# A change to a kernel

A Trainium2 kernel in Tile. Each change is traced through the code before it is run; then its result is given, and at the end why.

## The inputs

From the reference program:

~~~python
D_MODEL = 1024
BATCH = 1
SEQ = 256
DEPTH = 2
D_MIX = D_MODEL
HG_HEADS = 4
HG_DK = 128
HG_DV = 128
HG_W = HG_HEADS * HG_DV
HG_CHUNK = 64
NSA_HEADS = 8
NSA_KV_HEADS = 2
NSA_DH = 64
NSA_G = NSA_HEADS // NSA_KV_HEADS
NSA_W = NSA_HEADS * NSA_DH
KV_W = NSA_KV_HEADS * NSA_DH
CMP_BLOCK = 32
CMP_STRIDE = 16
CMP_HIDDEN = 128
SLC_BLOCK = 64
SLC_TOPK = 16
SLC_Q_BLOCK = 64
WINDOW = 512
Q_BLOCK = 128
FORCE_SCORE = 1e4
ROPE_THETA = 500000.0
ROPE_DIM = NSA_DH // 4
PLE_DIM = 256
RMS_EPS = 1e-6
IN_SPLITS = (HG_W,) * 5 + (NSA_W,) + (KV_W,) * 6 + (3 * NSA_HEADS, NSA_W)
IN_COLS = 5 * HG_W + NSA_W + 6 * KV_W + 3 * NSA_HEADS + NSA_W
N_EVEN = (DEPTH + 1) // 2
N_ODD = DEPTH // 2
LRU_WIDTH = D_MODEL // 2
LRU_HEADS = 8
LRU_HEAD_DIM = LRU_WIDTH // LRU_HEADS
LRU_CONV = 4
LRU_C = 8.0
LRU_MIN_RAD = 0.9
LRU_MAX_RAD = 0.999
SC_WIDTH = D_MODEL // 2
SC_CONV = 3
EVEN_IN = 2 * LRU_WIDTH + 3 * SC_WIDTH
SGU_WIDTH = D_MODEL // 2
SGU_HEADS = 8
CHUNK = 128
FOX_HEADS = 8
def setup_inputs(seed=0):
    out = dict(first_inputs(seed))
    for name, value in second_inputs(seed + 1).items():
        if name != "x":
            out[name + "_2"] = value
    return out
def setup_inputs(seed=0):
    import zlib
    import numpy as np
    out = dict(_drawn_inputs(seed))
    spreads = {}
    factors = {'hgrn_onorm_g': 4.602,
     'nsa_qnorm_g': 8.0,
     'nsa_knorm_g': 8.0,
     'cmp_pe': 4.902,
     'ple_norm_g': 5.378,
     'lru_ba_2': 8.0,
     'lru_bx_2': 5.257,
     'sgu_norm_2': 5.59,
     'fox_bf_2': 4.945,
     'sgu_b_2': 2.892}
    for name, (base, spread) in spreads.items():
        noise = np.random.default_rng([zlib.crc32(name.encode()), seed]).standard_normal(out[name].shape)
        drawn = base * np.exp(spread * noise) if base else spread * noise
        out[name] = __import__('jax').numpy.asarray(drawn.astype(out[name].dtype))
    for name, factor in factors.items():
        out[name] = (out[name] * factor).astype(out[name].dtype)
    return out
~~~

## The kernel

This version passes the check below. Parts that the changes do not touch are left out, as marked.

~~~python
import math
from contextlib import ExitStack
import numpy as np
import concourse.bass as bass
import concourse.tile as tile
from concourse import mybir
from concourse._compat import with_exitstack
F32 = mybir.dt.float32
F32R = mybir.dt.float32r
BF = mybir.dt.bfloat16
U8 = mybir.dt.uint8
AF = mybir.ActivationFunctionType
OP = mybir.AluOpType
AX = mybir.AxisListType.X
P = 128
T = 256
D = 1024
DEPTH = 2
DFF = 2816
NB = DFF // P
NCB = 15
NC = 16
EPS = 1e-6
NEG = -1e30
TINY = 1e-37
RAW, WB = 3, 5
PAIRS = [4 * g + j for j in range(4) for g in range(2)]
IN_GROUPS = [
# ... lines 29 to 40 left out
def _pack(w, groups):
    out, offs, at = [], {}, 0
    nk = w.shape[0] // P
    for name, pieces in groups:
        cols = np.concatenate([np.arange(a, a + n) for a, n in pieces])
        out.append(w[:, cols].reshape(nk, P, len(cols)).transpose(1, 0, 2).reshape(P, -1))
        offs[name] = (at, nk, len(cols))
        at += nk * len(cols)
    return np.concatenate(out, axis=1), offs
def _blocks(n, w=P, base=0):
    return [(f"{base}_{j}", [(base + j * w, w)]) for j in range(n)]
ODD_GROUPS = [("f", [(2560, 8)])] + [(f"q{j}", [(1024 + j * P, P)]) for j in range(4)] + \
    [(f"k{j}", [(1536 + j * P, P)]) for j in range(4)] + \
    [("v", [(2048, 512)]), ("g", [(512, 512)])] + [(f"u{j}", [(j * P, P)]) for j in range(4)]
EVEN_GROUPS = [(f"{n}{j}", [(b * 512 + j * P, P)]) for b, n in ((0, "xa"), (1, "ga")) for j in range(4)] + \
    [(f"{n}{j}", [(b * 512 + j * P, P)]) for j in range(4) for b, n in ((2, "cp"), (4, "vb"), (3, "bp"))]
UP_GROUPS = [(f"{n}{b}", [(o + b * P, P)]) for b in range(NB) for n, o in (("g", 0), ("v", DFF))]
DOWN_GROUPS = [("a", [(0, 512)]), ("b", [(512, 512)])]
def _consts():
    f = np.float32
    c = {}
    c["ident"] = np.eye(P, dtype=f)
    m = np.zeros((P, 9, P), f)
    for t in range(P):
        m[: t + 1, 0, t] = 1
        m[t + 1:, 8, t] = 1
        for lv in range(7):
# ... lines 68 to 71 left out
            else:
                m[t + 1:mid, 1 + lv, t] = 1
    c["lev"] = m.reshape(P, -1)
    lm = np.zeros((P, 7, 2, 64), f)
    for lv in range(7):
        w = 64 >> lv
        up = [t for t in range(P) if t % (2 * w) >= w]
        for n, t in enumerate(up):
            s0 = t // (2 * w) * 2 * w
            lm[s0:s0 + w, lv, :, n] = 1
    c["lmask"] = lm.reshape(P, -1)
    u = np.zeros((P, T), f)
    for s in range(P):
        u[s, s:] = 1
    c["cum"] = u
    c["causal"] = np.where(np.arange(P)[None, :] <= np.arange(P)[:, None], 0.0, NEG).astype(f)
    sel = np.zeros((P, 2, 64), f)
    for s in range(P):
        sel[s, s % 2, s // 2] = 1
    c["sel"] = sel.reshape(P, -1)
    inv = np.power(f(500000.0), -np.arange(0, 16, 2, dtype=f) / f(16)).astype(f)
    ang = (np.arange(T, dtype=f)[:, None] * inv[None, :]).astype(f)
    co, si = np.cos(ang).astype(f), np.sin(ang).astype(f)
    rope = np.stack([np.concatenate([co, co], 1), np.concatenate([-si, si], 1)], 1)
    c["rope"] = rope.reshape(2, P, 32).transpose(1, 0, 2).reshape(P, 64)
    end = np.arange(NCB) * 16 + 31
    ok = np.zeros((T, NC), bool)
    ok[:, :NCB] = end[None, :] <= np.arange(T)[:, None]
    ok = ok.reshape(2, P, NC).transpose(1, 0, 2)
    c["cmask"] = np.concatenate([np.where(ok, 0.0, NEG).astype(f).reshape(P, -1), ok.astype(f).reshape(P, -1)], 1)
    oh = np.zeros((P, 8, P), f)
    for h in range(8):
        oh[h, h] = -1
        oh[32 + h, h] = -1
    c["onehot"] = oh.reshape(P, -1)
    r = np.arange(P)
    c["bmask"] = np.concatenate([r[:, None] // 32 == np.arange(4), r[:, None] // NC % 2 == np.arange(2)], 1).astype(f)
    c["sel4"] = np.tile(np.eye(32, dtype=f), (4, 1))
    return c
def _host(i):
    a = {}
    a["x"] = i["x"].reshape(2, P, D)
    a["pT"] = i["p"].reshape(DEPTH, T, 2, P).transpose(0, 3, 2, 1).reshape(DEPTH, P, 2 * T)
    for l in range(DEPTH):
        a[f"win{l}"], offs = _pack(i["w_in"][l], IN_GROUPS)
        rows = np.concatenate([np.arange(512)] + [512 + n * 64 + np.arange(64) for n in PAIRS])
        a[f"wout{l}"], o2 = _pack(i["w_out"][l][rows], DOWN_GROUPS)
        a[f"wpg{l}"], _ = _pack(i["w_pg"][l], DOWN_GROUPS)
        a[f"wpp{l}"], opp = _pack(i["w_pp"][l], DOWN_GROUPS)
        a[f"up{l}"], oup = _pack(i["ffn_up_2"][l], UP_GROUPS)
        w = i["ffn_down_2"][l]
        a[f"down{l}"] = w.reshape(NB, P, D).transpose(1, 0, 2).reshape(P, -1)
    a["ein"], oev = _pack(i["mix0_w_in_2"][0], EVEN_GROUPS)
    a["eout"], _ = _pack(np.roll(i["mix0_w_out_2"][0], 512, axis=0), DOWN_GROUPS)
    a["oin"], ood = _pack(i["mix1_w_in_2"][0], ODD_GROUPS)
    a["oout"], _ = _pack(np.roll(i["mix1_w_out_2"][0], 512, axis=0), DOWN_GROUPS)
    offs = {"win": offs, "out": o2, "pp": opp, "up": oup, "ein": oev, "oin": ood}
    w1 = i["cmp_w1"].reshape(DEPTH, 2, 16, P, P)
    a["cw1"] = w1.transpose(0, 1, 3, 2, 4).reshape(DEPTH, 2, P, 16 * P)
    a["cw2"] = i["cmp_w2"].transpose(0, 2, 1, 3).reshape(DEPTH, P, 2 * 64)
    bd = np.zeros((P, 2, 4, P), np.float32)
    for n, name in enumerate(("lru_wa_2", "lru_wx_2")):
        w = i[name][0]
        for j in range(4):
            bd[:64, n, j, :64] = w[2 * j]
            bd[64:, n, j, 64:] = w[2 * j + 1]
    a["bd"] = bd.reshape(P, -1)
    a["ws"] = i["sgu_w_2"][0].transpose(2, 0, 1).reshape(P, 8 * P)
    cols, at, off = [], 0, {}
    def col(name, x):
        nonlocal at
        off[name] = at
        cols.append(x)
        at += x.shape[1]
    def ch(x):
        return x.reshape(-1, P).T
    col("onorm", i["hgrn_onorm_g"].T)
    pe = i["cmp_pe"].reshape(DEPTH, 2, 16, P).transpose(3, 0, 1, 2).reshape(P, -1)
    col("pe", pe)
    for k in range(4):
        col(f"lcw{k}", ch(i["lru_conv_w_2"][0, k]))
    col("lcb", ch(i["lru_conv_b_2"][0]))
    col("ba", ch(i["lru_ba_2"][0]))
    col("bx", ch(i["lru_bx_2"][0]))
    col("lam", ch(i["lru_lambda_2"][0]))
    for k in range(3):
        col(f"scw{k}", ch(i["sconv_w_2"][0, k]))
    col("scb", ch(i["sconv_b_2"][0]))
    col("bf", np.pad(i["fox_bf_2"].reshape(8, 1), ((0, P - 8), (0, 0))))
    for l in range(DEPTH):
        for k in range(3):
# ... lines 163 to 172 left out
    ):
        off[name] = at
        rows.append(x.reshape(-1))
        at += x.size
    a["rowp"] = np.concatenate(rows)[None, :]
    offs["row"] = off
    a["lb"] = i["hgrn_lb"].reshape(1, -1)
    a["sgub"] = i["sgu_b_2"][0]
    a["sgun"] = i["sgu_norm_2"].reshape(1, -1)
    gn = np.concatenate([i["norm_g"], i["ple_norm_g"], i["mix0_norm_2"], i["mix1_norm_2"], i["ffn_norm_2"]], axis=0)
    a["gn"] = gn.reshape(-1, 8, P).transpose(2, 0, 1).reshape(P, -1)
    a["gfin"] = i["final_norm_2"].reshape(1, D)
    a["c_stage"] = np.concatenate([tab.pop("lev"), tab.pop("lmask")], axis=1)
    for k, v in tab.items():
        a["c_" + k] = v
    return {k: np.ascontiguousarray(v) for k, v in a.items()}, offs
@with_exitstack
def body(ctx: ExitStack, tc: tile.TileContext, a: dict, offs: dict, out: bass.AP):
    nc = tc.nc
    const = ctx.enter_context(tc.tile_pool(name="const", bufs=1))
    wp = ctx.enter_context(tc.tile_pool(name="wp", bufs=WB))
    xp = ctx.enter_context(tc.tile_pool(name="xp", bufs=2))
    wk = ctx.enter_context(tc.tile_pool(name="wk", bufs=1))
    sm = ctx.enter_context(tc.tile_pool(name="sm", bufs=6))
    pp = ctx.enter_context(tc.tile_pool(name="pp", bufs=1, space=bass.MemoryType.PSUM))
    BUFS = dict(t2=2, lf=4, kT=3, vh=2, pr=2, pts=2, gate=4, s4=4, s1=2, w8=2, kk=1, y=2, nz=2, kN=1, pw=1,
                sm=4, sn=2, ss=4, sr=4, R=2, sh=3, sa=6, sc=6, sf=4,
                acc=3, pA=2, pM=1, pB=1, pC=1)
    def s1(name, dt=F32, tag="s1"):
        return wk.tile([P, 256], dt, tag=tag, name=name, bufs=BUFS[tag])
    def s2(name, dt=F32, tag="t2"):
        return wk.tile([P, 512], dt, tag=tag, name=name, bufs=BUFS[tag])
    def s4(name, dt=F32, tag="s4"):
        return wk.tile([P, 1024], dt, tag=tag, name=name, bufs=BUFS[tag])
    def small(name, n=8, tag="sm"):
        return sm.tile([P, 32], F32, tag=tag, name=name, bufs=BUFS[tag])[:, :n]
    def ps_(name, tag):
        return pp.tile([P, 512], F32, tag=tag, name=name, bufs=BUFS[tag])
    def pacc(name):
        return ps_(name, "acc")
    def dma(o, i):
        nc.sync.dma_start(o, i)
    V, A, G, PE = nc.vector, nc.scalar, nc.gpsimd, nc.tensor
    def act(o, i, f, **kw):
        A.activation(o, i, f, **kw)
    def tt(o, x, y, op):
        V.tensor_tensor(o, x, y, op=op)
    def bc(ap, n):
        return ap.unsqueeze(2).to_broadcast([ap.shape[0], ap.shape[1], n])
    def bm(ap, n):
        return ap.unsqueeze(1).to_broadcast([ap.shape[0], n, ap.shape[1]])
    h = [const.tile([P, D], F32, name=f"h{H}") for H in range(2)]
    gn = const.tile([P, a["gn"].shape[1]], F32, name="gn")
    ident = const.tile([P, P], F32, name="ident")
    dma(ident, a["c_ident"])
    def load_x(H, c):
        dma(h[H][:, c * 512:(c + 1) * 512], a["x"][H][:, c * 512:(c + 1) * 512])
    def rowb(t, name):
        ap = a[name]
        dma(t, bass.AP(tensor=ap.tensor, offset=ap.offset, ap=[[0, P], [1, ap.shape[1]]]))
    lev = const.tile([P, 9 * P], F32R, name="lev")
    lmask = const.tile([P, 7 * P + 4 * P], U8, name="lmask")
    causal = const.tile([P, T], BF, name="causal")
    identb = const.tile([P, P], BF, name="identb")
    cmaskb = const.tile([P, 2, NC], BF, name="cmaskb")
    colp = const.tile([P, a["colp"].shape[1]], F32, name="colp")
    def view(name, *shape):
        o, n = offs["col"]["c_" + name], math.prod(shape)
        ap = colp[:, o:o + n]
        return ap if len(shape) == 1 else ap.rearrange("p (a b) -> p a b", a=shape[0])
    cum, sel, rope = view("cum", T), view("sel", 2, 64), view("rope", 2, 32)
    cmask, bmask, sel4 = view("cmask", 4, NC), view("bmask", 6), view("sel4", 32)
    rowp = const.tile([P, a["rowp"].shape[1]], F32, name="rowp")
    lru = const.tile([P, 16], F32, name="lru")
    ones = const.tile([P, P], F32, name="ones")
    mh = const.tile([P, 8], F32, name="mh")
    lp = {}
    AT = [const.tile([P, 4, P], F32, name=f"AT{H}") for H in range(2)]
    def params():
        dma(colp, a["colp"])
        rowb(rowp, "rowp")
        V.tensor_copy(cmaskb, cmask[:, 0:2, :])
    def masks():
        t = wk.tile([P, 2048], F32, tag="w8", name="stage", bufs=BUFS["w8"])
        dma(t, a["c_stage"])
        act(lev, t[:, :9 * P], AF.Copy)
        V.tensor_copy(lmask[:, :7 * P], t[:, 9 * P:])
        t = s1("causraw")
        dma(t[:, :P], a["c_causal"])
        V.tensor_copy(causal[:, P:], t[:, :P])
        G.memset(causal[:, :P], 0.0)
        G.tensor_copy(lmask[:, 7 * P:].rearrange("p (h t) -> p h t", h=4), bm(ident, 4))
        G.tensor_copy(identb, ident)
        for H in range(2):
            G.memset(AT[H], 0.0)
    G.memset(mh, -0.5)
    G.memset(ones, 1.0)
    def cp(name, j=0, n=1):
        o = offs["col"][name] + j
        return colp[:, o:o + n]
    def wload(name, off, n):
        res = []
        for o in range(0, n, 1024):
            w = min(1024, n - o)
            raw = wp.tile([P, 1024], F32, tag="raw", name="raw", bufs=RAW)
            dma(raw[:, :w], a[name][:, off + o:off + o + w])
            hi = wp.tile([P, 1024], F32R, tag="whi", name="whi")
            lo = wp.tile([P, 1024], F32R, tag="wlo", name="wlo")
            act(hi[:, :w], raw[:, :w], AF.Copy)
            tt(lo[:, :w], raw[:, :w], hi[:, :w], OP.subtract)
            res.append((hi, lo))
        return res
    def wgroup(mat, tab, name, then=None):
        off, nk, n = offs[tab][name]
        per = min(nk, max(1, 1024 // n))
        res = []
        for k in range(0, nk, per):
            c = min(per, nk - k)
            (hi, lo), = wload(mat, off + k * n, c * n)
            res += [(hi[:, j * n:(j + 1) * n], lo[:, j * n:(j + 1) * n]) for j in range(c)]
            if then is not None:
                then(k)
        return res
    def mm(o, l, r, start=True, stop=True):
        PE.matmul(o, l, r, start=start, stop=stop)
    def mm3(o, l, r, start, stop):
        mm(o, l[0], r[0], start, False)
        mm(o, l[0], r[1], False, False)
        mm(o, l[1], r[0], False, stop)
    def xk(x, k, H=None):
        sl = slice(0, T) if H is None else slice(H * P, (H + 1) * P)
        return x[0][:, k, sl], x[1][:, k, sl]
    def proj_both(x, w, name, tag="acc", mid={}, late=False):
        ps = [ps_(f"{name}{H}", tag) for H in range(2)]
        n = len(w)
        for kh in range(2):
            ks = range(kh * n // 2, (kh + 1) * n // 2)
            ids = [(k, H) for H in range(2) for k in ks] if kh and late else [(k, H) for k in ks for H in range(2)]
            for k, H in ids:
                if H == 0 and k in mid:
                    mid[k]()
                mm3(ps[H][:, :w[k][0].shape[1]], xk(x, k, H), w[k], k == 0, k == n - 1)
        return ps
    def proj_fm(o, x, w, ks=range(8)):
        for k in ks:
            mm3(o, w[k], xk(x, k), k == 0, k == 7)
    def new_x(name):
        return (xp.tile([P, 8, T], F32R, tag="xhi", name=name + "hi"),
                xp.tile([P, 8, T], F32R, tag="xlo", name=name + "lo"))
    def split(o, k, sl, src):
        act(o[0][:, k, sl], src, AF.Copy)
        tt(o[1][:, k, sl], src, o[0][:, k, sl], OP.subtract)
    def to_x(x, H, src, gain):
        sl = slice(H * P, (H + 1) * P)
        ps = ps_("xT", "acc")
        for j in range(4):
            PE.transpose(ps[:, j * P:(j + 1) * P], src[:, j * P:(j + 1) * P], ident)
        p3 = ps.rearrange("p (k t) -> p k t", k=4)
        act(x[0][:, :4, sl], p3, AF.Identity, scale=gain)
        V.scalar_tensor_tensor(x[1][:, :4, sl], p3, gain, x[0][:, :4, sl], op0=OP.mult, op1=OP.subtract)
    def rpow(o, v):
        G.tensor_tensor(o, v, mh[:, :v.shape[1]], op=OP.pow)
    class Norm:
        def __init__(self, n, name):
            self.g = gn[:, 8 * n:8 * n + 8]
            self.x = new_x(name)
            self.ss = small("ss", 4, "ss")
            self.early, self.late = [], []
        def part(self, H, c):
            hc = h[H][:, c * 512:(c + 1) * 512]
            def turn():
                ps = ps_("xT", "acc")
                for j in range(4):
                    PE.transpose(ps[:, j * P:(j + 1) * P], hc[:, j * P:(j + 1) * P], ident)
                xs = [[t[:, 4 * c + j, H * P:(H + 1) * P] for j in range(4)] for t in self.x]
                for j in range(4):
                    act(xs[0][j], ps[:, j * P:(j + 1) * P], AF.Copy, scale=self.g[:, 4 * c + j:4 * c + j + 1])
                for j in range(4):
                    V.scalar_tensor_tensor(xs[1][j], ps[:, j * P:(j + 1) * P], self.g[:, 4 * c + j:4 * c + j + 1],
                                           xs[0][j], op0=OP.mult, op1=OP.subtract)
            def square():
                act(s2("jk"), hc, AF.Square, accum_out=self.ss[:, 2 * c + H:2 * c + H + 1])
            if c:
                self.late += [(turn, square)]
            else:
                turn()
                self.early.append(square)
        def turn(self, H):
            self.late[H][0]()
            if H == 0:
                return
            for sq in self.early + [sq for _, sq in self.late]:
                sq()
            v = small("v", 2, "sn")
            tt(v, self.ss[:, 0:2], self.ss[:, 2:4], OP.add)
            V.tensor_scalar(v, v, 1.0 / D, EPS, op0=OP.mult, op1=OP.add)
            r, half, neg = small("r", 2, "sr"), small("rh", 2, "sr"), small("rn", 2, "sr")
            rpow(r, v)
            V.tensor_scalar(half, r, 0.5, None, op0=OP.mult)
            V.tensor_scalar(neg, r, -1.0, None, op0=OP.mult)
            self.rs = [[t[:, H:H + 1] for t in (r, half, neg)] for H in range(2)]
        def turns(self):
            return {1: lambda: self.turn(0), 3: lambda: self.turn(1)}
        def rows(self):
            R = s1("R", tag="R")
            ps = ps_("R", "acc")
            for H in range(2):
                PE.transpose(ps[:, H * P:(H + 1) * P], self.rs[H][0].to_broadcast([P, P]), ident)
            V.tensor_copy(R, ps[:, :T])
            return R
    class Last:
        def __init__(self):
            self.o = []
            self.g = s4("gfin")
            rowb(self.g, "gfin")
            self.ss = [small("ss", 2, "ss") for H in range(2)]
        def part(self, H, c):
            cs = slice(c * 512, (c + 1) * 512)
            act(s2("jk", tag="t2"), h[H][:, cs], AF.Square, accum_out=self.ss[H][:, c:c + 1])
            o = s2("fin", tag="kT")
            tt(o, h[H][:, cs], self.g[:, cs], OP.mult)
            self.o.append(o)
            if c == 0:
                return
            v = small("v", 1, "sn")
            tt(v, self.ss[H][:, 0:1], self.ss[H][:, 1:2], OP.add)
            V.tensor_scalar(v, v, 1.0 / D, EPS, op0=OP.mult, op1=OP.add)
            r = small("r", 1, "sr")
            rpow(r, v)
            act(self.o[-2], self.o[-2], AF.Copy, scale=r)
            V.tensor_scalar(o, o, r, None, op0=OP.mult)
            for c in range(2):
                dma(out[H * P:(H + 1) * P, c * 512:(c + 1) * 512], self.o[c - 2])
    def add_h(H, c, ps):
        sl = slice(c * 512, (c + 1) * 512)
        tt(h[H][:, sl], ps, h[H][:, sl], OP.add)
    def out_proj(mat, y, after):
        for c, nm in enumerate(("a", "b")):
            w = wgroup(mat, "out", nm)
            pj = proj_both(y, w, "po", "pA" if c else "acc", late=c == 1)
            for H in range(2):
                add_h(H, c, pj[H])
                after(H, c)
    def head_rstd(ps, nh, width, scale, bias, tag="t2", st="sm", f=None):
        sq = s2("sq", tag=tag)
        n = nh * width
        act(sq[:, :n], ps, AF.Square, scale=1.0 if f is None else f)
        ss = small("hss", nh, st)
        V.tensor_reduce(ss, sq[:, :n].rearrange("p (h d) -> p h d", h=nh), axis=AX, op=OP.add)
        v = small("hv", nh, st)
        V.tensor_scalar(v, ss, scale, bias, op0=OP.mult, op1=OP.add)
        r = small("hr", nh, st)
        rpow(r, v)
# ... lines 426 to 428 left out
    def attention(H, q, k, pv, extra=None, gate=None):
# ... lines 430 to 432 left out
        nm = small("anm", 8, "sa")
        for part in range(8 // (2 * hb)):
            pt2 = []
            for par in range(2):
                ps = ps_("as", "pA")
                p3 = ps.rearrange("p (h s) -> p h s", h=hb)
                j0 = part * hb
                mm(p3, identb, bm(causal[:, (1 - H) * P:], hb), True, False)
                for j in range(hb):
                    n = 2 * (j0 + j) + par
                    if extra is not None:
                        extra(p3[:, j, :], n, nk)
                    mm(p3[:, j, :], q(n), k(n)[:, :nk], False, j == hb - 1)
                c = slice(par * 4 + j0, par * 4 + j0 + hb)
                V.tensor_reduce(nm[:, c], p3, axis=AX, op=OP.max, negate=True)
                pr = s2("pr", tag="pr")
                pr3 = pr.rearrange("p (h s) -> p h s", h=hb)
                for j in range(hb):
                    i = par * 4 + j0 + j
                    act(pr3[:, j, :], p3[:, j, :], AF.Exp, bias=nm[:, i:i + 1], accum_out=sums[:, i:i + 1])
                f = small("af", 4, "sf")[:, :hb]
                V.reciprocal(f, sums[:, c])
# ... lines 455 to 458 left out
                for j in range(hb):
                    for b in range(H + 1):
                        i = b * hb + j
                        PE.transpose(pt[:, i * P:(i + 1) * P], pr3[:, j, b * P:(b + 1) * P], ident)
                pts = s2("pts", tag="pts")
                V.tensor_copy(pts, pt)
                pt2.append(pts)
            pv(j0, hb, pt2)
    def v3(ap, n=8):
        return ap.rearrange("p (h d) -> p h d", h=n)
    def first_layer(l, nx, nxt, whf=None, lb=None, between=None, masks=lambda: None, then=lambda: None):
        win = lambda nm: wgroup(f"win{l}", "win", nm)
        ro = offs["row"]
        qg = rowp[:, ro["qg"] + l * 64:ro["qg"] + (l + 1) * 64]
# ... lines 473 to 479 left out
        masks()
        halves = lambda t: [t[:, :512], t[:, 512:]]
        F, e = s4("F"), s4("e")
        for H in range(2):
            act(halves(F)[H], pj[H], AF.Copy, scale=rs[H][0])
        act(e, F, AF.Abs)
        kk = s4("kk", tag="kk")
        if lb is None:
            act(e, e, AF.Exp, scale=-1.0)
            act(e, e, AF.Ln, bias=1.0)
            V.scalar_tensor_tensor(kk, F, 0.0, e, op0=OP.max, op1=OP.add)
            V.scalar_tensor_tensor(F, F, 0.0, e, op0=OP.min, op1=OP.subtract)
            act(kk, kk, AF.Exp, scale=-1.0)
        else:
# ... lines 494 to 507 left out
        for f in halves(F):
            lf = (s2("lfh", F32R, "lf"), s2("lfl", F32R, "lf"))
            act(lf[0], f, AF.Copy)
            tt(lf[1], f, lf[0], OP.subtract)
            lfs.append(lf)
        qT = s4("hqT").rearrange("p (j t) -> p j t", j=4)
# ... lines 514 to 522 left out
        for H in range(2):
            kv = s1("kv")
            act(kv, pj[H][:, :256], AF.Copy, scale=rs[H][0])
            for j in range(4):
                for par in range(2):
                    mm(kvp[par * 64:(par + 1) * 64, j, H * 64:(H + 1) * 64], kv[:, j * 64:(j + 1) * 64], sel[:, par, :])
        blks = blocks(l, kvp)
        kns = []
        for H in range(2):
# ... lines 532 to 540 left out
        w = win("hi")
        vh = []
        pj = proj_both(x, w, "hi")
        for H in range(2):
            ps = pj[H]
            v = s2("vh", tag="vh")
            act(v, ps, AF.Copy, scale=rs[H][0])
            vh.append(v)
        ks = []
        for kk in kks:
            pt = ps_("hkT", "pB")
            for n in range(4):
                PE.transpose(pt[:, n * P:(n + 1) * P], kk[:, n * P:(n + 1) * P], ident)
            kT = s2("hkT", tag="kT")
            V.tensor_copy(kT, pt)
# ... lines 556 to 558 left out
        for H, kn in enumerate(kns):
            pt = ps_("kT", "pB")
            for j in range(2):
                PE.transpose(pt[:, j * P:(j + 1) * P], kn[:, j * P:(j + 1) * P], ident)
            V.tensor_copy(kTn[:, :, H * P:(H + 1) * P], pt[:, :T].rearrange("p (j t) -> p j t", j=2))
        ys = [s2("y", tag="y") for H in range(2)]
        Ktop = s2("Ktop", tag="kT")
        for H in range(2):
            o = hgrn(H, lfs[H], ks[H], qT, vh, Ktop)
            r = head_rstd(o, 4, P, 16.0 / P, 16 * EPS, "pr", "sh")
            tt(v3(ys[H], 4), v3(o, 4), bc(r, P), OP.mult)
# ... lines 570 to 577 left out
        for H in range(2):
# ... lines 579 to 583 left out
            qr = s2("qr")
            act(qr, qn, AF.Copy)
            rope_heads(v3(qr), v3(qn), 8, H)
            for dst, src in ((qnT, qn), (qrT, qr)):
                pt = ps_("qT", "pB")
                for j in range(4):
                    PE.transpose(pt[:, j * P:(j + 1) * P], src[:, j * P:(j + 1) * P], ident)
                V.tensor_copy(dst[:, :, H * P:(H + 1) * P], pt.rearrange("p (j t) -> p j t", j=4))
        next(comp)
        for H in range(2):
            ps = pj[H]
            vv = s1("vv")
            act(vv, ps[:, :256], AF.Copy, scale=rs[H][0])
            g = sm.tile([P, 24], F32, tag="g24", name="g24", bufs=3)
            act(g, ps[:, 256:280], AF.Exp, scale=rs[H][2])
# ... lines 599 to 628 left out
        pT = s2("pT", tag="kT")
        dma(pT, a["pT"][l])
        px = tuple(s2(n, F32R, "kT") for n in ("pxh", "pxl"))
        act(px[0], pT, AF.Copy)
        tt(px[1], pT, px[0], OP.subtract)
        px = tuple(t.rearrange("p (k t) -> p k t", k=2) for t in px)
        pw = {}
        for c, nm in enumerate(("a", "b")):
            w = wgroup(f"wpp{l}", "pp", nm)
            pj = proj_both(px, w, "pp")
            for H in range(2):
                ps = pj[H]
                t = s2("pw", tag="lf")
                act(t, ps, AF.Copy, scale=0.5)
                pw[H, c] = t
        for H in range(2):
            to_x(y, H, ys[H], cp("onorm", l))
        for H in range(2):
# ... lines 647 to 653 left out
        nx = Norm(DEPTH + l, "xB")
        out_proj(f"wout{l}", y, nx.part)
        x = nx.x
        nb, nx = nx, nxt()
        for c, nm in enumerate(("a", "b")):
            w = wgroup(f"wpg{l}", "out", nm)
            pj = proj_both(x, w, "pg", "pA" if c else "acc", {} if c else nb.turns(), c == 1)
            for H in range(2):
# ... lines 662 to 665 left out
                tt(h[H][:, sl], t, h[H][:, sl], OP.add)
                nx.part(H, c)
        return nx
    def rope_heads(dst, src, nh, H):
        c, s = rope[:, H, :16], rope[:, H, 16:]
        tA = sm.tile([P, 8, 16], F32, tag="rA", name="rA", bufs=1)[:, :nh]
        tB = sm.tile([P, 8, 16], F32, tag="rB", name="rB", bufs=1)[:, :nh]
        tt(tA, src[:, :, :16], bm(c, nh), OP.mult)
        tt(tB[:, :, :8], src[:, :, 8:16], bm(s[:, :8], nh), OP.mult)
        tt(tB[:, :, 8:], src[:, :, :8], bm(s[:, 8:], nh), OP.mult)
        tt(dst[:, :, :16], tA, tB, OP.add)
    def blocks(l, kvp):
        res = []
        for n in range(2):
            blk = s2("blk", tag="gate").rearrange("p (j g c) -> p j g c", j=16, g=2)
            G.memset(blk[:, :, :, NCB:], 0.0)
            for g in range(2):
                src = kvp[:, 2 * n + g, :]
                src = bass.AP(tensor=src.tensor, offset=src.offset, ap=[src.ap[0], [1, 16], [8, NCB]])
                o = offs["col"]["pe"] + (l * 2 + n) * 16
                tt(blk[:, :, g, :NCB], src, bc(colp[:, o:o + 16], NCB), OP.add)
            res.append(blk.rearrange("p j g c -> p j (g c)"))
        return res
    def compress(l, blks, kg):
        hT = small("hT", 32, "sc")
        hv = small("hv", 32, "sc")
        w2 = wk.tile([P, 2, 64], F32, tag="cw2", name="cw2", bufs=1)
        dma(w2.rearrange("p a b -> p (a b)"), a["cw2"][l])
        hq = []
        for n in range(2):
            w1 = wk.tile([P, 2048], F32, tag="w8", name="cw1", bufs=BUFS["w8"])
# ... lines 697 to 714 left out
        sq = sm.tile([32, 64], F32, tag="ksq", name="ksq", bufs=1)
        ss = small("kss", 1, "sc")[:32]
        act(sq, pk, AF.Square, accum_out=ss)
# ... lines 718 to 721 left out
        kc = sm.tile([32, 2, 64], F32, tag="kc", name="kc", bufs=1)
# ... lines 723 to 728 left out
        VB = wk.tile([P, 2, 64], F32, tag="VB", name="VB", bufs=1)
# ... lines 730 to 733 left out
        kcT = wk.tile([P, 2, NC], F32, tag="kcT", name="kcT", bufs=1)
# ... lines 735 to 739 left out
    def hgrn(H, lf, kT, qT, vh, Ktop):
# ... lines 741 to 752 left out
        for hp in range(2):
            hs = slice(2 * hp, 2 * hp + 2)
            E = wk.tile([P, 8, 2, P], F32, tag="w8", name="E2", bufs=BUFS["w8"])
# ... lines 756 to 763 left out
            for lv in range(7):
                w = 64 >> lv
                X = E[:, lv0 + lv, :, :]
# ... lines 767 to 779 left out
            if H == 0:
                tt(Ktop[:, hp * 256:(hp + 1) * 256].rearrange("p (h t) -> p h t", h=2), E[:, tops], kT[:, hs], OP.mult)
                for i in range(2):
                    n = 2 * hp + i
                    mm(o[:, n * P:(n + 1) * P], AT[0][:, n, :], vh[0][:, n * P:(n + 1) * P])
            else:
                tt(E[:, tops], E[:, tops], q[:, hs], OP.mult)
                px = ps_("ptop", "pM")
                for i in range(2):
                    n = 2 * hp + i
                    mm(px[:, i * P:(i + 1) * P], Ktop[:, n * P:(n + 1) * P], E[:, tops, i, :])
                st = s1("stop", tag="pts")
                V.tensor_copy(st, px[:, :256])
                for i in range(2):
                    n = 2 * hp + i
                    sl = slice(n * P, (n + 1) * P)
                    mm(o[:, sl], AT[1][:, n, :], vh[1][:, sl], True, False)
                    mm(o[:, sl], st[:, i * P:(i + 1) * P], vh[0][:, sl], False, True)
        return o
    def nsa(H, qnT, qrT, kTn, vs, kcT, VB, g):
        sl = slice(H * P, (H + 1) * P)
        gates = g.rearrange("p (b j g) -> p b j g", b=3, j=4)
        po = ps_("no", "pC")
        ps = ps_("cs", "pM")[:, :P]
        mm(v3(ps), identb, bm(cmaskb[:, H, :], 8), True, False)
        for j in range(4):
            mm(ps[:, j * 32:(j + 1) * 32], qnT[:, j, sl], kcT, False, j == 3)
        p3 = v3(ps)
        m = small("cm", 8, "sa")
        V.tensor_reduce(m, p3, axis=AX, op=OP.max)
        e = sm.tile([P, 8, NC], F32, tag="ce", name="ce", bufs=1)
        tt(e, p3, bc(m, NC), OP.subtract)
        act(e, e, AF.Exp)
        tt(e, e, bm(cmask[:, 2 + H, :], 8), OP.mult)
        f = small("csum", 8, "sa")
        V.tensor_reduce(f, e, axis=AX, op=OP.add)
# ... lines 816 to 819 left out
        pt = ps_("cpt", "pM")[:, :P]
        PE.transpose(pt, e.rearrange("p h c -> p (h c)"), ident)
        es = s2("ces", tag="pts")
        tt(es.rearrange("p (j t) -> p j t", j=4), bm(pt, 4), bc(bmask[:, :4], P), OP.mult)
        mm(po, VB, es, True, False)
        for br in range(2):
            def pv(j0, hb, pts):
                for b in range(H + 1):
                    for par in range(2):
                        mm(po[par * 64:(par + 1) * 64, j0 * P:(j0 + hb) * P],
                           vs[b][:, br * P + par * 64:br * P + (par + 1) * 64],
                           pts[par][:, b * hb * P:(b + 1) * hb * P], False, br == 1 and j0 + hb == 4 and b == H)
            attention(H, lambda n: qrT[(n % 2) * 64:(n % 2 + 1) * 64, n // 2, sl],
                      lambda n: kTn[(n % 2) * 64:(n % 2 + 1) * 64, br, :], pv, gate=gates[:, 1 + br])
        return po
    def conv_sh(dst, src, w, k):
        V.scalar_tensor_tensor(dst[:, k:], src[:, :T - k], w, dst[:, k:], op0=OP.mult, op1=OP.add)
    def lru_params():
        c, t = lp, s2("lru")[:, :4]
        c["ba"], c["bx"], c["sp"], c["sp2"] = (lru[:, 4 * j:4 * j + 4] for j in range(4))
        V.tensor_scalar(c["ba"], cp("ba", 0, 4), 0.5, None, op0=OP.mult)
        V.tensor_scalar(c["bx"], cp("bx", 0, 4), 0.5, None, op0=OP.mult)
        lam = cp("lam", 0, 4)
        act(t, lam, AF.Abs)
        act(t, t, AF.Exp, scale=-1.0)
        act(t, t, AF.Ln, bias=1.0)
        V.scalar_tensor_tensor(c["sp"], lam, 0.0, t, op0=OP.min, op1=OP.subtract)
        V.tensor_scalar(c["sp2"], c["sp"], 4.0, None, op0=OP.mult)
        V.tensor_scalar(c["sp"], c["sp"], -2.0, None, op0=OP.mult)
    def even_layer(nx, nxt):
        x = nx.x
        win = lambda nm: wgroup("ein", "ein", nm)
        y = new_x("yC")
        pa = [ps_("xa", t)[:, :T] for t in ("pB", "pC", "acc", "acc")]
        wa = [win(f"xa{j}") for j in range(3)]
        for j in range(3):
# ... lines 856 to 861 left out
        R = nx.rows()
        R2 = s1("R2", tag="R")
        tt(R2, R, R, OP.mult)
        bd = wk.tile([P, 1024], F32, tag="w8", name="bd", bufs=BUFS["w8"]).rearrange("p (a b c) -> p a b c", a=2, b=4)
        dma(bd.rearrange("p a b c -> p (a b c)"), a["bd"])
        lr, lt = (s4(n).rearrange("p (j t) -> p j t", j=4) for n in ("lr", "lt"))
        li = s4("li").rearrange("p (j t) -> p j t", j=4)
        xcs = []
        def conv(j):
            xr = s1("xr", tag="lf")
            tt(xr, pa[j], R, OP.mult)
            xc = s1("xc", tag="gate")
            act(xc, xr, AF.Identity, scale=cp("lcw3", j), bias=cp("lcb", j))
            for k in range(1, 4):
                conv_sh(xc, xr, cp(f"lcw{3 - k}", j), k)
            xcs.append(xc)
        def gates(j):
            xc = xcs[j]
            pg = ps_("lg", "pA")
            for n in range(2):
                mm(pg[:, n * T:(n + 1) * T], bd[:, n, j, :], xc)
            act(lr[:, j, :], pg[:, :T], AF.Tanh, scale=0.5, bias=lp["ba"][:, j:j + 1])
            act(li[:, j, :], pg[:, T:], AF.Tanh, scale=0.5, bias=lp["bx"][:, j:j + 1])
            z, z2 = lp["sp"][:, j:j + 1], lp["sp2"][:, j:j + 1]
            act(lt[:, j, :], lr[:, j, :], AF.Tanh, scale=z, bias=z)
            act(lr[:, j, :], lr[:, j, :], AF.Exp, scale=z2, bias=z2)
            V.scalar_tensor_tensor(li[:, j, :], li[:, j, :], 1.0, xc, op0=OP.add, op1=OP.mult)
            V.scalar_tensor_tensor(li[:, j, :], lr[:, j, :], 1.0, li[:, j, :], op0=OP.add, op1=OP.mult)
        def scan():
            act(lt, lt, AF.Sqrt, scale=0.25)
            tt(li, li, lt, OP.mult)
            for n in range(4):
                V.tensor_tensor_scan(lt[:, n, :], lr[:, n, :], li[:, n, :], 0.0, op0=OP.mult, op1=OP.add)
        def gate(j):
            ps = pacc("ga")[:, :T]
            proj_fm(ps, x, win(f"ga{j}"))
            g = s1("lga", tag="t2")
            tt(g, ps, R, OP.mult)
            act(g, g, AF.Gelu_apprx_tanh)
            tt(g, g, lt[:, j, :], OP.mult)
            split(y, 4 + j, slice(0, T), g)
        def short_in(j):
            pc = pacc("cpv")
            proj_fm(pc[:, :T], x, win(f"cp{j}"))
            proj_fm(pc[:, T:], x, win(f"vb{j}"))
            return pc
        def short(j, pc):
# ... lines 909 to 915 left out
            tt(o, o, R, OP.mult)
            pb = ps_("bp", ("pM", "pB", "pC", "pM")[j])[:, :T]
            proj_fm(pb, x, win(f"bp{j}"))
            tt(o, pb, o, OP.mult)
# ... lines 920 to 931 left out
        nx = nxt()
        out_proj("eout", y, nx.part)
        return nx
    def odd_layer(nx, nxt):
        x = nx.x
        win = lambda nm: wgroup("oin", "oin", nm)
        sg = s2("sgun", tag="lf")
        rowb(sg, "sgun")
        t = s4("ohraw")
        dma(t, a["c_onehot"])
        onehot = wk.tile([P, 8 * P], F32R, tag="s4", name="onehot", bufs=BUFS["s4"])
        V.tensor_copy(onehot, t)
        oh = onehot.rearrange("p (h t) -> p h t", h=8)
        ws = s4("ws").rearrange("p (h t) -> p h t", h=8)
        dma(ws.rearrange("p h t -> p (h t)"), a["ws"])
        G.tensor_tensor(ws, ws, bm(cum[:, :P], 8), op=OP.mult)
        w = win("v")
# ... lines 949 to 951 left out
        for H in range(2):
            ps = pj[H]
            v = s2("ovs", tag="vh")
            act(v, ps, AF.Copy, scale=rs[H][0])
            vs.append(v)
        pc = ps_("pc", "pB")[:8, :T]
# ... lines 958 to 962 left out
        act(fe, fe, AF.Exp, scale=-1.0)
        act(fe, fe, AF.Ln, bias=1.0)
        V.scalar_tensor_tensor(fb, fb, 0.0, fe, op0=OP.min, op1=OP.subtract)
        V.tensor_tensor_scan(fe, ones[:8, 0:1].to_broadcast([8, T]), fb, 0.0, op0=OP.mult, op1=OP.add)
        cr = s1("cr", F32R)
        G.memset(cr.bitcast(F32), 0.0)
        act(cr[:8], fe, AF.Copy)
        tt(cr[32:40], fe, cr[:8], OP.subtract)
        qT = s4("oqT").rearrange("p (j t) -> p j t", j=4)
        kT = s4("okT").rearrange("p (j t) -> p j t", j=4)
# ... lines 973 to 980 left out
        def extra(s, n, nk):
            mm(s, oh[:, n, :], cr[:, :nk], False, False)
        for H in range(2):
            sl = slice(H * P, (H + 1) * P)
            po = ps_("fo", "pC")
            def pv(j0, hb, pts):
                for j in range(hb):
                    for b in range(H + 1):
                        for par in range(2):
                            n = 2 * (j0 + j) + par
                            i = b * hb + j
                            mm(po[par * 64:(par + 1) * 64, (j0 + j) * P:(j0 + j + 1) * P], vs[b][:, n * 64:(n + 1) * 64],
                               pts[par][:, i * P:(i + 1) * P], b == 0, b == H)
            attention(H, lambda n: qT[(n % 2) * 64:(n % 2 + 1) * 64, n // 2, sl],
                      lambda n: kT[(n % 2) * 64:(n % 2 + 1) * 64, n // 2, :], pv, extra)
            split(y, slice(0, 4), sl, po.rearrange("p (j t) -> p j t", j=4))
        sb = s2("sgub", tag="pw")
        sap = a["sgub"]
        for par in range(2):
            dma(sb[par * 64:(par + 1) * 64].rearrange("p (j t) -> p j t", j=4),
                bass.AP(tensor=sap.tensor, offset=sap.offset + par * P, ap=[[0, 64], [2 * P, 4], [1, P]]))
        w = win("g")
        pj = proj_both(x, w, "og")
        ms = []
        for H in range(2):
# ... lines 1006 to 1011 left out
            for n in range(8):
                mm(pm[n % 2 * 64:n % 2 * 64 + 64, n // 2 * P:(n // 2 + 1) * P], g[:, n * 64:(n + 1) * 64], ws[:, n, :])
            m = s2("mx", tag="nz")
            tt(m, pm, sb, OP.add)
# ... lines 1016 to 1028 left out
        nx = nxt()
        out_proj("oout", y, nx.part)
        return nx
    def ffn(l, nx, nxt):
        x = nx.x
        po = {(H, c): ps_(f"pd{H}{c}", "pC" if H * c else "acc") for H in range(2) for c in range(2)}
        tags = ("pM", "pB", "pA", "pA")
        up = lambda n, b: wgroup(f"up{l}", "up", f"{n}{b}")
        LEAD = 3
        ups = []
        def rest(b, w, ks):
            proj_fm(ups[b][:, :T], x, w, ks)
            proj_fm(ups[b][:, T:], x, up("v", b))
# ... lines 1042 to 1049 left out
        R = nx.rows()
        hls = []
        def down(b, ids):
            hl = hls[b]
            if b not in dw:
                (dw[b],) = wload(f"down{l}", b * D, D)
            wh, wl = dw[b]
            for H, c in ids:
                sl, cs = slice(H * P, (H + 1) * P), slice(c * 512, (c + 1) * 512)
                mm3(po[H, c], (hl[:, 0, sl], hl[:, 1, sl]), (wh[:, cs], wl[:, cs]), b == 0, b == NB - 1)
        dw = {}
        LAG = 3
        every = [(H, c) for c in range(2) for H in range(2)]
        for b in range(NB):
# ... lines 1064 to 1069 left out
            gv = s2("fc", tag="lf").rearrange("p (n t) -> p n t", n=2)
            for n in range(2):
                j = b + n * NB
                src, c = p[:, n * T:(n + 1) * T], gv[:, n, :]
                act(c, src, AF.Identity, scale=cp(f"fcw{l}2", j), bias=cp(f"fcb{l}", j))
                conv_sh(c, src, cp(f"fcw{l}1", j), 1)
                conv_sh(c, src, cp(f"fcw{l}0", j), 2)
            act(gv[:, 0, :], gv[:, 0, :], AF.Silu)
            tt(gv[:, 0, :], gv[:, 0, :], gv[:, 1, :], OP.mult)
            hl = s2("fhl", F32R, "gate").rearrange("p (n t) -> p n t", n=2)
            act(hl[:, 0, :], gv[:, 0, :], AF.Copy)
            tt(hl[:, 1, :], gv[:, 0, :], hl[:, 0, :], OP.subtract)
            hls.append(hl)
            if b >= LAG:
                down(b - LAG, every)
        nx = nxt()
        last = Last() if nx is None else None
        order = every if nx is not None else [(H, c) for H in range(2) for c in range(2)]
        for i in order:
            for b in range(NB - LAG, NB):
                down(b, [i])
            H, c = i
            add_h(H, c, po[i])
            if nx is not None:
                nx.part(H, c)
            else:
                last.part(H, c)
        return nx
    def bound(lb):
        lw = s4("lb")
        rowb(lw, "lb")
        l3 = lw.rearrange("p (n c) -> p n c", n=2)
        mx = s2("lbm", tag="nz")
        tt(mx, lw[:, :512], lw[:, 512:], OP.max)
        tt(l3, l3, bm(mx, 2), OP.subtract)
        act(lw, lw, AF.Exp)
        tt(mx, lw[:, :512], lw[:, 512:], OP.add)
        V.reciprocal(mx, mx)
        lb.extend(s2("lb", tag="kT") for _ in range(2))
        tt(lb[0], l3[:, 1, :], mx, OP.mult)
        V.scalar_tensor_tensor(lb[1], l3[:, 0, :], 0.5, mx, op0=OP.mult, op1=OP.mult)
    def run():
        nx = Norm(0, "xA0")
        load_x(0, 0)
        dma(gn, a["gn"])
        nx.part(0, 0)
        def then(k):
            if k == 0:
                load_x(1, 0)
                nx.part(1, 0)
        whf = wgroup("win0", "win", "hf", then)
        for H in range(2):
            load_x(H, 1)
            nx.part(H, 1)
        params()
        lb = []
        nx = first_layer(0, nx, lambda: Norm(1, "xA1"), whf, masks=masks, then=lambda: bound(lb))
        nx = first_layer(1, nx, lambda: Norm(2 * DEPTH, "xC"), None, lb, lru_params)
        nx = even_layer(nx, lambda: Norm(2 * DEPTH + 2, "xD"))
        nx = ffn(0, nx, lambda: Norm(2 * DEPTH + 1, "xE"))
        nx = odd_layer(nx, lambda: Norm(2 * DEPTH + 3, "xF"))
        ffn(1, nx, lambda: None)
    run()
def kernel(**inputs):
    import concourse.bacc as bacc
    from concourse.bass_utils import run_bass_kernel_spmd
    arrays, offs = _host({k: np.asarray(v) for k, v in inputs.items()})
    nc = bacc.Bacc("TRN2", target_bir_lowering=False, num_devices=1)
    arrays = {f"in_{k}_dram": v for k, v in arrays.items()}
    aps = {k[3:-5]: nc.dram_tensor(k, v.shape, mybir.dt.from_np(v.dtype), kind="ExternalInput").ap()
           for k, v in arrays.items()}
    out = nc.dram_tensor("out_0_dram", (T, D), F32, kind="ExternalOutput").ap()
    with tile.TileContext(nc) as tc:
        body(tc, aps, offs, out)
    r = run_bass_kernel_spmd(nc, [arrays], core_ids=[0])
    return r.results[0]["out_0_dram"].reshape(1, T, D)
~~~

## The check

Each version is built for the chip and then run in the instruction-level simulator with its race detector on. The run must end, and the outputs must be finite and agree with the reference within bounds. A version can fail by a data race, a semaphore race, a deadlock, NaN or inf, wrong values, a read of memory that it has not written, or a refusal by the build. The simulator fills memory that was never written with NaN and refuses most reads of bytes that still belong to an earlier tile. Tile gives a tile its slot at its first write; tiles of one tag take their slots in the order in which the code first writes them, while other ready work may be reordered; a deadlock over slots is found when the kernel is built.

## Change 1, to the kernel above

~~~diff
--- before.py
+++ after.py
@@ -111,6 +111,7 @@
 def _host(i):
     a = {}
     a["x"] = i["x"].reshape(2, P, D)
+    a["xT"] = i["x"].reshape(T, 8, P).transpose(2, 1, 0).reshape(P, 8 * T)
     a["pT"] = i["p"].reshape(DEPTH, T, 2, P).transpose(0, 3, 2, 1).reshape(DEPTH, P, 2 * T)
     for l in range(DEPTH):
         a[f"win{l}"], offs = _pack(i["w_in"][l], IN_GROUPS)
@@ -224,7 +225,6 @@
     h = [const.tile([P, D], F32, name=f"h{H}") for H in range(2)]
     gn = const.tile([P, a["gn"].shape[1]], F32, name="gn")
     ident = const.tile([P, P], F32, name="ident")
-    dma(ident, a["c_ident"])
     def load_x(H, c):
         dma(h[H][:, c * 512:(c + 1) * 512], a["x"][H][:, c * 512:(c + 1) * 512])
     def rowb(t, name):
@@ -357,6 +357,17 @@
             else:
                 turn()
                 self.early.append(square)
+        def given(self, c, xT):
+            for i in range(2):
+                k, src = c + i, xT[:, i * T:(i + 1) * T]
+                g = self.g[:, k:k + 1]
+                act(self.x[0][:, k], src, AF.Copy, scale=g)
+                V.scalar_tensor_tensor(self.x[1][:, k], src, g, self.x[0][:, k], op0=OP.mult, op1=OP.subtract)
+        def squares(self):
+            def square(H, c):
+                act(s2("jk"), h[H][:, c * 512:(c + 1) * 512], AF.Square, accum_out=self.ss[:, 2 * c + H:2 * c + H + 1])
+            self.early = [lambda H=H: square(H, 0) for H in range(2)]
+            self.late = [(lambda: None, lambda H=H: square(H, 1)) for H in range(2)]
         def turn(self, H):
             self.late[H][0]()
             if H == 0:
@@ -1109,18 +1120,25 @@
         tt(lb[0], l3[:, 1, :], mx, OP.mult)
         V.scalar_tensor_tensor(lb[1], l3[:, 0, :], 0.5, mx, op0=OP.mult, op1=OP.mult)
     def run():
+        warm = wk.tile([P, 512], BF, tag="pts", name="warm", bufs=BUFS["pts"])
+        V.memset(warm, 0.5)
+        ps = ps_("warm", "pC")
+        for _ in range(12):
+            mm(ps, warm[:, :P], warm)
         nx = Norm(0, "xA0")
-        load_x(0, 0)
         dma(gn, a["gn"])
-        nx.part(0, 0)
+        def given(c):
+            t = s2("xT", tag="vh")
+            dma(t, a["xT"][:, c * T:(c + 2) * T])
+            nx.given(c, t)
+        given(0)
         def then(k):
-            if k == 0:
-                load_x(1, 0)
-                nx.part(1, 0)
+            if k < 6:
+                given(k + 2)
+            load_x(k // 4, k // 2 % 2)
         whf = wgroup("win0", "win", "hf", then)
-        for H in range(2):
-            load_x(H, 1)
-            nx.part(H, 1)
+        nx.squares()
+        dma(ident, a["c_ident"])
         params()
         lb = []
         nx = first_layer(0, nx, lambda: Norm(1, "xA1"), whf, masks=masks, then=lambda: bound(lb))
~~~

### Trace

1. The hunks in order.
 - `_host` gains `a["xT"]`, a [128, 2048] DRAM input.
 - The early `dma(ident, a["c_ident"])` is removed.
 - `Norm` gains `given`, which writes `x[0][:, k]` and `x[1][:, k]` from an SBUF tile, and `squares`, which refills `early` and `late`.
 - `run` gains a bf16 tile `warm` on tag "pts", a PSUM tile on "pC" and twelve matmuls.
 - The four `nx.part` calls of the first norm go. `given(c)` comes in, with tiles on tag "vh" (2 slots), and `then(k)` loads both xT and h pieces.
 - `nx.squares()` and the moved ident DMA stand after `wgroup`.

2. Layout of `xT`. `i["x"].reshape(T, 8, P)` indexes [t, k, p] = x[t, 128k+p]. The transpose (2, 1, 0) gives [p, k, t], and the reshape puts k·256+t in the free dimension. BATCH is 1, so 256·8·128 = 262144 elements match. The old path was `PE.transpose` of `hc[:, j*P:(j+1)*P]`, written to `t[:, 4 * c + j, H * P:(H + 1) * P]`: partition = feature inside block 4c+j, free = token. The two layouts agree, with token t = H·128 + row. `a["x"]` still holds x as (2, 128, 1024), so h is unaffected.

3. Does the slice in `given` pick the right columns? `a["xT"][:, c * T:(c + 2) * T]` for c = 0 is columns 0..511, blocks 0 and 1. For c = 6 it is 1536..2047, blocks 6 and 7. The tile from `s2` is [128, 512] fp32, which matches. Inside, `k, src = c + i, xT[:, i * T:(i + 1) * T]` pairs block c+i with its own 256 tokens. The gain `self.g[:, k:k + 1]` is the column the old code named `4 * c + j`. Values and indices hold.

4. Trips of `then`. `per = min(nk, max(1, 1024 // n))`. The IN_GROUPS lines are left out, but `act(halves(F)[H], pj[H], AF.Copy, ...)` consumes 512 columns of the projection, so n = 512 and per = 2. With K = 1024, nk = 8 and k runs 0, 2, 4, 6.
 - k=0: given(2), load_x(0, 0).
 - k=2: given(4), load_x(0, 1).
 - k=4: given(6), load_x(1, 0).
 - k=6: no given, load_x(1, 1).
 With `given(0)` before, blocks 0 to 7 are all written once, and the four h quarters are all loaded once. Nothing is left as NaN in x or h.

5. Operands of `given`. `act(self.x[0][:, k], src, AF.Copy, scale=g)` has SBUF source and destination, each [128, 256], with a [128, 1] scale. Float32r output by Copy is the form `split` uses too. `V.scalar_tensor_tensor` now has two SBUF tensor inputs, `src` and `x[0][:, k]`. Could that be the quadrant hazard? The Trainium skill's VectorE page limits it to two SBUF inputs that start in different quadrants. Both start at partition 0, and so does g. The hazard does not arise.

6. Who writes `gn` before `g` is read? `dma(gn, a["gn"])` precedes `given(0)` in code order, and Tile derives the dependency from that write to the ACT and VectorE reads. The class line `self.g = gn[:, 8 * n:8 * n + 8]` only makes a view.

7. Slots of "vh". There are four `xT` tiles on two slots. The third, from given(4), needs the first released. The first is read by two activations and two vector ops, which need only its DMA, `gn`, and the x tiles of a fresh "xhi"/"xlo" slot. None of them needs a later "vh" tile. Could the weight ring block them? "raw" has 3 slots, and each raw piece is freed by its own `act` and `tt`. "whi" and "wlo" have 5 slots for the 4 pieces of hf, so no matmul has to run first. Later, `v = s2("vh", tag="vh")` in `first_layer` finds both slots free once block 7 is built. There is no cycle.

8. `warm`. The tile is [128, 512] bf16, 1024 bytes in a tag whose slots are already 2048 bytes from `s2("pts", tag="pts")`, so no space grows. `V.memset(warm, 0.5)` writes all 512 columns. `mm(ps, warm[:, :P], warm)` has K = 128, M = 128, N = 512: exactly one 2 KiB bank, with both operands bf16. The moving limit of 512 is met. The sums are 128·0.25 = 32, finite.

9. Twelve matmuls write the same bank with start=True, stop=True and no reader between. Is this a write race? All twelve are on TensorE on the full array, one row tile. The Trainium skill's TensorE page says matmuls start and complete in program order, so the writes are ordered. They all clear and overwrite, and no other accumulation group is open in the bank, since "pC" has one slot. What follows on "pC"? A later user, for instance `po = ps_("no", "pC")` in `nsa`, starts with `mm(po, VB, es, True, False)`, which clears the bits and overwrites. Set has_written bits therefore cannot leak in. If hidden lines place another "pC" tile first, they still get the slot through Tile's release, which follows all accessors of `warm`'s PSUM tile. PSUM tags sum to 3+2+1+1+1 = 8 banks, unchanged.

10. A PSUM tile that is never read: does it keep the slot? Release depends on accessors, here the twelve writes. They depend only on the memset, so the slot comes free. The same holds for the "pts" slot.

11. `ident`. Its DMA now stands after `wgroup` and `nx.squares()`. Readers before that point in code order would read memory that has not been written. Between the tile's creation and the new DMA the code runs: memsets of `mh` and `ones`, the memset of `warm` and its twelve matmuls, `Norm(0)`, the `gn` DMA, `given`, `wgroup` with the `load_x` DMAs of `then`, `squares`. `wgroup` uses only Copy and subtract. `masks()` reads `ident` in `bm(ident, 4)` and `G.tensor_copy(identb, ident)`, but is called inside `first_layer`. The old `turn` closures that read it are gone for this norm. Every reader comes after the write.

12. `squares`. Closures bind H by default argument: `lambda H=H: square(H, 0)`. `late` becomes [(no-op, square(0,1)), (no-op, square(1,1))]. In `turn(0)`, `self.late[H][0]()` does nothing and returns. In `turn(1)` the loop runs four squares into `ss` columns 0, 1, 2, 3 through `2 * c + H`. All four columns feed `tt(v, self.ss[:, 0:2], self.ss[:, 2:4], OP.add)`. That is the same set as `early` plus `late` before. The reads of `h` follow the four load_x DMAs in code order.

13. Is `turn` still what completes x? Previously blocks 4 to 7 were written in `turn`, at mid keys 1 and 3. Now they are written earlier, inside `wgroup`, before any matmul on x. The call with the mid table is in left-out lines of `first_layer`, unchanged. `rs` is made in `turn(1)` as before. The projections hold their two "acc" tiles while the mid hook ran `ps_("xT", "acc")`; now the hook takes none, so pressure on "acc" only falls.

14. Closures in `run`: `given` reads `nx`, reassigned later by `first_layer`. All calls of `given` occur before that. The inner function `given` and the method `nx.given` do not clash. The local `ps` of `run` shadows nothing used there.

15. Numerics: the DMA of fp32 x gives the same bits that the identity transpose moved, followed by the same split into hi and lo. No bound is approached.

16. Weighing. No fault was found on any printed path. The riskiest new access is the set of twelve unread matmuls into "pC", closed by TensorE's program order and by the starting matmul of the next group. The second is the late ident load, closed by `dma(ident, a["c_ident"])` standing before `params()` and `masks`. The forecast is that the version passes. The remaining doubt lies in left-out lines and in how the build treats an unread PSUM tile.

Verdict before the run: it passes the check (chance of passing: 94 in 100).

### Result

The version passed the check. It also gave the right result on a Trainium2 chip.

## Why change 1 passed

A near version read memory that it had not written, or went out of bounds:

~~~text
RuntimeError: Attempt to read data for sbuf tensor ident_76 (id: 9) accessed memory that's uninitialized
~~~

From that version to this one:

~~~diff
--- before.py
+++ after.py
@@ -254,5 +254,4 @@
         V.tensor_copy(cmaskb, cmask[:, 0:2, :])
     def masks():
-        dma(ident, a["c_ident"])
         t = wk.tile([P, 2048], F32, tag="w8", name="stage", bufs=BUFS["w8"])
         dma(t, a["c_stage"])
@@ -1140,4 +1139,5 @@
         whf = wgroup("win0", "win", "hf", then)
         nx.squares()
+        dma(ident, a["c_ident"])
         params()
         lb = []
~~~

The place where this could most easily have broken is the first write of `ident`. The change deletes the early `dma(ident, a["c_ident"])` and puts it after `whf = wgroup(...)` and `nx.squares()`, before `first_layer`. Up to that point nothing printed reads `ident`: `given` uses `act` and `scalar_tensor_tensor` on the DMA-loaded `xT`, `squares` replaces every transposing closure of the first norm, and `wgroup` only copies and subtracts.

The near version placed the same DMA at the top of `masks()`. The simulator stopped on `ident_76`, "accessed memory that's uninitialized". Only the DMA's place differs, and printed code between the two places, `params()` included, does not read `ident`. So the early reader is likely in the left-out lines of `first_layer` before `masks()`; the message does not name it. The deciding rule comes from the code and the message: a tile must be written earlier in the traced code than its first read. In the kernel before the change, the DMA directly after the tile's creation gave this.

The rest also holds: `then` at k = 0, 2, 4, 6 completes eight x blocks and four h quarters, and the twelve `warm` matmuls fill one bank, ordered by TensorE's in-order completion as the Trainium skill states on its TensorE page.

The trace in hindsight. The forecast was right. Step 11 decided it: it listed the code between the tile's creation and the moved DMA, and found no reader of `ident`. Steps 4, 7 and 12 closed coverage of x, the two "vh" slots and the four sums. The counts hold: four `given` calls, 128·0.25 = 32, eight PSUM banks. Step 4 inferred n = 512 with `IN_GROUPS` left out, and steps 9 and 13 rested partly on left-out lines. The pass settles step 16's doubt about the build accepting a PSUM tile that is never read.

To carry over. When the load of a shared constant is moved later, list every reader between the old and new place, including transposes inside helpers and closures, and check that the write still precedes the first of them in traced order.
